# A change to a kernel

A Trainium2 kernel in raw Bass. Each change is traced through the code before it is run; then its result is given, and at the end why.

## The inputs

From the reference program:

~~~python
D_MODEL = 1024
BATCH = 1
SEQ = 256
DEPTH = 2
CHUNK = 64
N_A_LAYERS = DEPTH // 2
N_B_LAYERS = DEPTH - N_A_LAYERS
HEAD_DIM = 64
MIX_WIDTH = D_MODEL
MEM_HEADS = 4
MEM_WIDTH = MEM_HEADS * HEAD_DIM
MIXER_WIDTH = MIX_WIDTH - MEM_WIDTH
POOL_WINDOWS = (2, 4, 8, 16)
POOL_GROUPS = len(POOL_WINDOWS)
POOL_GROUP_WIDTH = MIXER_WIDTH // POOL_GROUPS
ATTN_HEADS = MIXER_WIDTH // HEAD_DIM
KV_HEADS = 4
GQA_GROUP = ATTN_HEADS // KV_HEADS
WINDOW = 128
WINDOW_CHUNKS = WINDOW // CHUNK
ROT_DIM = HEAD_DIM // 4
ROPE_THETA = 500000.0
D_FF = ((8 * D_MODEL // 3 + 127) // 128) * 128
N_MEM = 256
EPS = 1e-6
NEG_INF = -1e30
kernel_name = 'hybrid_pool_swa_sink_yoco_encoder'
_drawn_inputs = setup_inputs
def setup_inputs(seed: int = 0) -> dict:
    key = jax.random.key(seed)
    ks = jax.random.split(key, 26)
    def nrm(k, shape, fan_in):
        return jax.random.normal(k, shape, jnp.float32) * (fan_in ** -0.5)
    def gain(k, shape):
        return 1.0 + 0.05 * jax.random.normal(k, shape, jnp.float32)
    start = jax.random.randint(ks[2], (BATCH, 1), 0, 4096, dtype=jnp.int32) * CHUNK
    positions = (start + jnp.arange(SEQ, dtype=jnp.int32)[None, :]).astype(jnp.int32)
    return {
        'x': jax.random.normal(ks[0], (BATCH, SEQ, D_MODEL), jnp.float32),
        'mem': jax.random.normal(ks[1], (BATCH, N_MEM, D_MODEL), jnp.float32),
        'positions': positions,
        'ffn1_norm': gain(ks[3], (DEPTH, D_MODEL)),
        'ffn1_w_gate_up': nrm(ks[4], (DEPTH, D_MODEL, 2 * D_FF), D_MODEL),
        'ffn1_w_down': nrm(ks[5], (DEPTH, D_FF, D_MODEL), D_FF),
        'mix_norm': gain(ks[6], (DEPTH, D_MODEL)),
        'w_in': nrm(ks[7], (DEPTH, D_MODEL, MIX_WIDTH), D_MODEL),
        'w_out': nrm(ks[8], (DEPTH, MIX_WIDTH, D_MODEL), MIX_WIDTH),
        'pool_w': nrm(ks[9], (N_A_LAYERS, POOL_GROUPS, POOL_GROUP_WIDTH, POOL_GROUP_WIDTH), POOL_GROUP_WIDTH),
        'pool_scale': gain(ks[10], (N_A_LAYERS, MIXER_WIDTH)),
        'attn_q_norm': gain(ks[11], (N_B_LAYERS, HEAD_DIM)),
        'attn_sinks': 0.5 * jax.random.normal(ks[12], (N_B_LAYERS, ATTN_HEADS), jnp.float32),
        'kv_norm': gain(ks[13], (D_MODEL,)),
        'w_kv': nrm(ks[14], (D_MODEL, 2 * KV_HEADS * HEAD_DIM), D_MODEL),
        'k_norm': gain(ks[15], (HEAD_DIM,)),
        'mem_norm': gain(ks[16], (DEPTH, D_MODEL)),
        'w_mem_kv': nrm(ks[17], (DEPTH, D_MODEL, 2 * MEM_WIDTH), D_MODEL),
        'mem_q_norm': gain(ks[18], (DEPTH, HEAD_DIM)),
        'mem_k_norm': gain(ks[19], (DEPTH, HEAD_DIM)),
        'ffn2_norm': gain(ks[20], (DEPTH, D_MODEL)),
        'ffn2_w_gate_up': nrm(ks[21], (DEPTH, D_MODEL, 2 * D_FF), D_MODEL),
        'ffn2_w_down': nrm(ks[22], (DEPTH, D_FF, D_MODEL), D_FF),
    }
def setup_inputs(seed=0):
    import zlib
    import numpy as np
    out = dict(_drawn_inputs(seed))
    spreads = {}
    factors = {'attn_q_norm': 8.0,
     'attn_sinks': 8.0,
     'kv_norm': 7.912,
     'k_norm': 8.0,
     'mem_norm': 8.0,
     'mem_q_norm': 8.0,
     'mem_k_norm': 8.0}
    for name, (base, spread) in spreads.items():
        noise = np.random.default_rng([zlib.crc32(name.encode()), seed]).standard_normal(out[name].shape)
        drawn = base * np.exp(spread * noise) if base else spread * noise
        out[name] = __import__('jax').numpy.asarray(drawn.astype(out[name].dtype))
    for name, factor in factors.items():
        out[name] = (out[name] * factor).astype(out[name].dtype)
    return out
~~~

## The kernel

This version passes the check below. Parts that the changes do not touch are left out, as marked.

~~~python
from contextlib import ExitStack
import numpy as np
import concourse.bass as bass
from concourse import mybir
F32 = mybir.dt.float32
F32R = mybir.dt.float32r
I32 = mybir.dt.int32
ALU = mybir.AluOpType
ACT = mybir.ActivationFunctionType
AX = mybir.AxisListType
P = 128
D = 1024
S = 256
NT = S // P
KC = D // P
FF = ((8 * D // 3 + 127) // 128) * 128
FB = 256
STEPS = FF // FB
HD = 64
MIXER = 768
# ... lines 21 to 23 left out
MEMH = 4
GROUPS = 4
GW = MIXER // GROUPS
GC = GW // 2
WINDOWS = (2, 4, 8, 16)
# ... lines 29 to 37 left out
SUM_BANK = 0
GU_BANK = 4
# ... lines 40 to 79 left out
def column_units(name, n):
    return (UNIT[name, n], UNIT[name, 2 + n]) if name.startswith("out") else (UNIT[name, 0], UNIT[name, 1])
FOLLOWING = {name: after for (name, _), (after, _) in zip(STAGES, STAGES[1:] + [(None, 0)])}
GAIN_ROWS = [("ffn1_norm", 0, 2), ("mem_norm", 2, 2), ("mix_norm", 4, 2), ("ffn2_norm", 6, 2), ("kv_norm", 8, 1)]
GAINS = 9
FIRST_GAINS = 2
# ... lines 86 to 95 stand in the diff
HEADREADY = ["mk0", "k1", "mk1"]
HEADTS = [("mq0", 7, 1), ("mk0", 6, 0), ("k1", 6, 2), ("mk1", 1, 3)]
QUERIES = [(0, 0), (0, 1), (1, 0), (1, 1)]
QUERY_BANK = (6, 7, 1, 3)
ROUNDS = [("mem", 0, 0, MEMH, 2 * P), ("mem", 1, 0, MEMH, 2 * P),
          ("band", 0, 0, 8, P), ("band", 1, 0, 8, P), ("band", 0, 8, 4, P), ("mem", 0, 0, MEMH, 2 * P),
          ("band", 1, 8, 4, P), ("mem", 1, 0, MEMH, 2 * P)]
LAYER_ROUNDS = [(0, 2), (2, 8)]
# ... lines 104 to 131 stand in the diff
    with ExitStack() as ctx:
        def sb(name, shape, dt=F32):
            return ctx.enter_context(nc.sbuf_tensor(name, shape, dt))
        def sem(name):
            return ctx.enter_context(nc.semaphore(name))
        ps = ctx.enter_context(nc.psum_tensor("ps", [P, 8, 512], F32))
# ... lines 138 to 142 left out
        ycat = sb("ycat", [P, NT, D])
        twice_keys = ycat[:, :, 0:KVH * 2 * HD].rearrange("p t (n w d) -> p t n w d", n=KVH, w=2)
        both = sb("mainT", [P, KC, 2, S], F32R)
        tr_hi = {n: sb(f"{n}T_hi", [P, KC, S], F32R) for n in ("side", "y")}
        tr_lo = {n: sb(f"{n}T_lo", [P, KC, S], F32R) for n in ("side", "y")}
        tr_hi["main"], tr_lo["main"] = both[:, :, 0, :], both[:, :, 1, :]
        zp_hi, zp_lo = (x["y"][:, :, :].rearrange("p k t -> p (k t)")[:, 0:NT * MIXER].rearrange("p (t d) -> p t d", t=NT)
# ... lines 150 to 153 left out
        actT_lo = sb("actT_lo", [P, 2, NT, P], F32R)
        endT_hi = sb("endT_hi", [P, 2, NT, P], F32R)
# ... lines 156 to 161 stand in the diff
        mkT = sb("mkT", [P, MEMH // 2, S])
        mqT = sb("mqT", [P, MEMH // 2, S])
# ... lines 164 to 183 stand in the diff
        inv_freq = sb("inv_freq", [P, RH])
        rope = sb("rope", [P, 12, NT, RH])
# ... lines 186 to 197 left out
        sink_p = sb("sink_p", [P, 2, 8])
        den = sb("den", [P, 2, 8])
# ... lines 200 to 209 left out
        first_landed = [sem(f"first_landed{k}") for k in range(KC)]
# ... lines 211 to 226 left out
        split_lo = [[sem(f"split_lo{t}{b}") for b in range(2)] for t in range(NT)]
# ... lines 228 to 260 left out
        pool_lo_ready = sem("pool_lo_ready")
        band_ready = sem("band_ready")
# ... lines 263 to 269 stand in the diff
        probs_turned = sem("probs_turned")
        pT_ready = sem("pT_ready")
        o_done = sem("o_done")
        o_ready = sem("o_ready")
# ... lines 274 to 281 left out
        def product_done(eng, t, first_done, count, unit):
            if t == 0:
                eng.wait_ge(first_done, count)
# ... lines 285 to 301 left out
        def split_no(name):
            return SPLITS.index(name) + 1
# ... lines 304 to 335 left out
        def slots(r):
            kind, t, h0, nh, width = ROUNDS[r]
            return [(w * (nh // 2) + q, w, q, 2 * q + w) for w in range(2) for q in range(nh // 2)]
        def score_view(r):
            kind, t, h0, nh, width = ROUNDS[r]
            bank = ROUND_BANK[r]
            return ps[:, bank:bank + 2, 0:nh // 2 * width].rearrange("p w (q k) -> p w q k", k=width)
        def scale_view(r):
            kind, t, h0, nh, width = ROUNDS[r]
# ... lines 345 to 348 left out
            first = 8 * t + (4 if kind == "mem" else 0)
            return head_rs[:, HEADNORMS.index("qm1"), first:first + 4]
        def scaled_by(r):
            kind, t, h0, nh, width = ROUNDS[r]
# ... lines 353 to 357 left out
        def slot_order(x):
            return x.rearrange("p (w q) -> p w q", w=2)
# ... lines 360 to 365 stand in the diff
        block = ctx.enter_context(nc.Block())
        @block.sync
        def _(sp):
# ... lines 369 to 449 left out
            for e in range(2):
                sp.wait_ge(h_ready[1][1], 6 + e)
                cols = slice(512 + e * 256, 512 + (e + 1) * 256)
                sp.dma_start(out_dram[:, 1, cols], h[:, 1, cols]).then_inc(out_landed, 16)
            sp.wait_ge(out_landed, 16 * (2 * NT + 1))
        @block.gpsimd
        def _(pool):
            step = [0]
            def link(ins):
                step[0] += 1
                ins.then_inc(pool_step, 1)
                pool.wait_ge(pool_step, step[0])
# ... lines 462 to 468 left out
            def head_roots(entry):
                name, t = (entry, None) if isinstance(entry, str) else entry
                x = HEADNORMS.index(name)
                cols = slice(0, 8) if t is None else slice(8 * t, 8 * t + 8)
# ... lines 473 to 483 left out
            nc.gpsimd.memset(head_gain_col[HD:HD + ROT, 2:3], 1.0).then_inc(ones_ready, 1)
            nc.gpsimd.memset(head_gain_col[HD:HD + ROT, 4:5], 1.0).then_inc(ones_ready, 1)
            pool.wait_ge(ones_ready, 5)
            small = [
                (inv_freq[:, :], a["c_inv_freq"].partition_broadcast(P)),
                (pos_i[:, 0:1], a["positions"][0, 0:P].rearrange("(p o) -> p o", o=1)),
# ... lines 490 to 498 stand in the diff
                (head_gain_col[HD:P, 1:2], a["mem_q_norm"][0].rearrange("(p o) -> p o", o=1)),
                (head_gain_col[ROT:HD, 2:3], a["k_norm"][ROT:HD].rearrange("(p o) -> p o", o=1)),
                (head_gain_col[HD + ROT:P, 2:3], a["k_norm"][ROT:HD].rearrange("(p o) -> p o", o=1)),
# ... lines 502 to 511 left out
            for name, first, n in GAIN_ROWS[1:]:
                src = a[name].rearrange("l (k p) -> (l k) p", p=P) if n == 2 else a[name].rearrange("(k p) -> k p", p=P)
                row = (first - FIRST_GAINS) * KC
                pool.dma_start(gain_rows[1][row:row + n * KC, :], src).then_inc(gains_landed[1], 16)
# ... lines 516 to 521 left out
            row_roots("H2")
            head_roots("mk0")
            pool.wait_ge(consts_landed, 16 * SMALL_LOADS)
# ... lines 525 to 530 stand in the diff
            head_roots("k1")
            row_roots("H7")
# ... lines 533 to 539 left out
        def _(act):
            def high(stage, unit, j, halves=(0, 1), turn=0):
                s, c = unit
                landings = 32 if s == UNIT["ffn0", 1][0] else 0
                for b in halves:
# ... lines 545 to 549 left out
                    else:
                        for kk in (2 * b, 2 * b + 1):
                            g = WEIGHT_GAIN[stage] * KC + 4 * j + kk
                            ins = nc.scalar.activation(w_hi[s][:, kk, :], w_raw[s][:, kk, :], ACT.Copy,
                                                       scale=gain_col[:, g:g + 1])
                    ins.then_inc(hi_ready[s], 1)
            def high_first(k):
                s, _ = FIRST_UNIT[k // 4]
                act.wait_ge(first_landed[k], 16)
                nc.scalar.copy(w_hi[s][:, k % 4, :], w_raw[s][:, k % 4, :]).then_inc(hi_ready[s] if k % 2 else first_hi, 1)
# ... lines 560 to 577 left out
            def split(name, t, b):
                if name in SCALES:
                    act.wait_ge(scaled[t][b], scale_no(name, t, b))
                    src = scaled_view(t, b)
                else:
                    act.wait_ge(turned[t][b], turn_no(name))
                    src = turned_view(name, t, b)
                nc.scalar.copy(tr_hi[SPLIT_INTO.get(name, "main")][:, 4 * b:4 * b + 4, t * P:(t + 1) * P],
                               src).then_inc(split_hi[t][b], 1)
# ... lines 587 to 615 left out
            def split_gained(part):
# ... lines 617 to 620 left out
                for kk in range(2):
                    k = 2 * part + kk
                    ins = nc.scalar.activation(tr_hi["main"][:, k, P:S], first_turned_view(1, part)[:, kk, :], ACT.Copy,
                                               scale=first_gain(k))
# ... lines 625 to 695 left out
            def head_copy(y):
                name, bank, g = HEADTS[y]
                if y == 0:
                    act.wait_ge(consts_landed, 16 * SMALL_LOADS)
# ... lines 700 to 705 left out
                nc.scalar.activation(dst[:, :, :].rearrange("p n t -> p (n t)"), src, ACT.Copy,
                                     scale=head_gain_col[:, g:g + 1]).then_inc(headT_ready, 1)
# ... lines 708 to 718 left out
            def z_copy(l, n, t):
# ... lines 720 to 724 left out
                scale, src, cols = row_scale(norm, t), ps[:, z_bank(l, t, n), :], slice(n * 512, (n + 1) * 512)
# ... lines 726 to 733 left out
            def query_squares(n, t):
                i = QUERIES.index((n, t))
                act.wait_ge(z_ready, 2 * NT + i + 1)
                before = ("qa1", 0) if i == 1 else "mk1" if i == 2 else ("qm1", 0)
# ... lines 738 to 743 stand in the diff
                kind, t, h0, nh, width = ROUNDS[r]
# ... lines 745 to 751 stand in the diff
                    ins = nc.scalar.activation(probs_view(r)[:, n, :], score_view(r)[:, w, q, :], ACT.Exp,
                                               bias=neg_max[:, r % 2, n:n + 1], scale=scale_view(r)[:, head:head + 1],
                                               accum_out=den[:, r % 2, n:n + 1])
                    if q == nh // 2 - 1:
                        ins.then_inc(probs_ready, 1)
# ... lines 757 to 761 left out
            nc.scalar.copy(gain_col[:, 0:FIRST_GAINS * KC], ps[:, TR_BANK, 0:FIRST_GAINS * KC]).then_inc(gains_ready, 1)
# ... lines 763 to 812 left out
            table_of(ACT.Exp)
# ... lines 814 to 831 stand in the diff
            high_unit("ffn2", 0)
            split("H45", 0, 0)
            split("H45", 1, 0)
            high_unit("ffn2", 1)
            split("H45", 0, 1)
            for t in range(NT):
                product_done(act, t, kv_done, 1, UNIT["kv", 1])
                act.wait_ge(row_scaled, row_scaled_no("H45", t))
                nc.scalar.activation(kv_sb[:, t, :], ps[:, KV_BANK + t, :], ACT.Copy,
                                     scale=row_scale("H45", t)).then_inc(kv_ready, 1)
# ... lines 842 to 880 left out
        def _(dve):
            step_count = [0]
            def link(ins):
                step_count[0] += 1
                ins.then_inc(dve_step, 1)
                dve.wait_ge(dve_step, step_count[0])
            def low(stage, unit, j, halves=(0, 1), turn=0):
                s, c = unit
                for b in halves:
                    dve.wait_ge(hi_ready[s], (c + turn) * 2 + (b + 1))
                    if stage not in WEIGHT_GAIN:
                        ins = nc.vector.tensor_tensor(half(w_lo[s], b), half(w_raw[s], b), half(w_hi[s], b).bitcast(F32),
                                                      ALU.subtract)
                    else:
                        for kk in (2 * b, 2 * b + 1):
                            g = WEIGHT_GAIN[stage] * KC + 4 * j + kk
                            ins = nc.vector.scalar_tensor_tensor(
# ... lines 898 to 910 left out
            def scale(name, t, b):
# ... lines 912 to 919 left out
            def split(name, t, b):
                dest = SPLIT_INTO.get(name, "main")
                hi = tr_hi[dest][:, 4 * b:4 * b + 4, t * P:(t + 1) * P]
                lo = tr_lo[dest][:, 4 * b:4 * b + 4, t * P:(t + 1) * P]
                dve.wait_ge(split_hi[t][b], split_no(name))
                nc.vector.tensor_tensor(lo, scaled_view(t, b) if name in SCALES else turned_view(name, t, b),
                                        hi.bitcast(F32), ALU.subtract).then_inc(split_lo[t][b], 1)
# ... lines 927 to 943 left out
            def split_gained(part):
# ... lines 945 to 948 left out
                for kk in range(2):
                    k = 2 * part + kk
                    ins = nc.vector.scalar_tensor_tensor(
# ... lines 952 to 1089 left out
            def head_scale(name):
                v = head_view(name)
                nh = v.shape[2]
# ... lines 1093 to 1095 left out
            def turn_pairs(v, first, tiles, tmp):
                nt, nh = v.shape[1], v.shape[2]
# ... lines 1098 to 1107 left out
            def query_turn(n, t):
                i = QUERIES.index((n, t))
                dve.wait_ge(q_squared, i + 1)
                nh = 8 if n == 0 else 4
                v = query_view(n, t)[:, 0:nh * HD].rearrange("p (o n d) -> p o n d", o=1, d=HD)
                turn_pairs(v, 8, slice(t, t + 1), rot["q"]).then_inc(q_ready, 1)
            def query_sums(n, t):
# ... lines 1115 to 1117 left out
                nc.vector.tensor_reduce(head_ss[:, x, 8 * t:8 * t + 8], head_scratch.rearrange("p (n d) -> p n d", d=HD),
                                        AX.X, ALU.add).then_inc(head_summed, 1)
            def gained_tables():
                dve.wait_ge(rope_ready, 1)
                for first, i in ((0, 0), (8, 1)):
                    for place, (table, half_no) in enumerate(((6, 0), (7, 1), (6, 1), (7, 0))):
                        g = rot_gain[:, i, half_no * RH:(half_no + 1) * RH].unsqueeze(1).to_broadcast([P, NT, RH])
                        ins = nc.vector.tensor_tensor(rope[:, first + place, :, :], rope[:, table, :, :], g, ALU.mult)
                link(ins)
            def rope_tables():
                dve.wait_ge(consts_landed, 16 * SMALL_LOADS)
# ... lines 1129 to 1149 left out
                nc.vector.tensor_scalar(to_cos, to_cos, float(np.pi / 2), None, ALU.add).then_inc(angle_ready, 1)
            def maxima(r):
                kind, t, h0, nh, width = ROUNDS[r]
# ... lines 1153 to 1155 left out
                if r >= 2:
                    dve.wait_ge(probs_ready, 2 * (r - 1))
# ... lines 1158 to 1161 left out
                if kind == "band":
                    s = by_half(sinks[:, h0:h0 + nh])
                    link(nc.vector.tensor_tensor(slot_order(mx), slot_order(mx), scale_of, ALU.mult))
                    link(nc.vector.tensor_tensor(slot_order(mx), slot_order(mx), s, ALU.max))
                    nc.vector.tensor_tensor(slot_order(sink_p[:, r % 2, 0:nh]), s, slot_order(mx), ALU.subtract)
                    nc.vector.tensor_scalar(neg, mx, -1.0, None, ALU.mult).then_inc(max_ready, 1)
# ... lines 1168 to 1176 stand in the diff
                for b in range(2):
# ... lines 1178 to 1187 stand in the diff
                dve.wait_ge(o_done, 2 * (r + 1))
                nc.vector.tensor_tensor(
                    ycat[:, t, base:base + nh * HD].rearrange("p (q w d) -> p q w d", w=2, d=HD),
                    ps[:, ROUND_BANK[r], 0:nh * HD].rearrange("p (q w d) -> p q w d", w=2, d=HD),
                    den[:, r % 2, 0:nh].rearrange("p (w q) -> p q w", w=2).unsqueeze(3).to_broadcast([P, nh // 2, 2, HD]),
                    ALU.mult).then_inc(o_ready, 1)
# ... lines 1194 to 1243 left out
            low_first(4)
            low_first(5)
# ... lines 1246 to 1259 stand in the diff
                dve.wait_ge(z_ready, Z_ORDER.index((0, n)) * NT + t + 1)
                nc.vector.scalar_tensor_tensor(out=zp_lo[:, t, cols], in0=ps[:, z_bank(0, t, n), 0:cols.stop - cols.start],
                                               scalar=row_scale("H2", t), in1=zp_hi[:, t, cols].bitcast(F32),
                                               op0=ALU.mult, op1=ALU.subtract).then_inc(pool_lo_ready, 1)
# ... lines 1264 to 1276 left out
            pool_low(1, 1)
            low_unit("out0", 0)
# ... lines 1279 to 1296 stand in the diff
            ffn(1, "H3", "H45", rope_tables)
            scale("H45", 0, 0)
# ... lines 1299 to 1309 left out
            def keys():
                dve.wait_ge(kv_ready, NT)
                nc.vector.tensor_copy(v_mixed[0:CHUNK, :], kv_sb[0:CHUNK, 1, 256:512]).then_inc(mixed_ready, 1)
                nc.vector.tensor_copy(v_mixed[CHUNK:P, :], kv_sb[CHUNK:P, 0, 256:512]).then_inc(mixed_ready, 1)
# ... lines 1314 to 1370 left out
        def _(pe):
# ... lines 1372 to 1402 left out
            def long_product(units, k, fb, j, tokens=slice(0, S), start=False, stop=False):
                cols = slice(j * FB + fb * P, j * FB + (fb + 1) * P)
# ... lines 1405 to 1482 left out
            def product(units, turn, t, dst, src, split_name, wait_src, hook=None, chunks=range(KC)):
                for k in chunks:
                    s, c = units[k // 4]
                    kk = k % 4
                    if hook is not None:
                        hook(k)
                    if wait_src and kk == 0:
                        pe.wait_ge(split_lo[t][k // 4], split_no(split_name))
                    if t == 0 and kk % 2 == 0:
                        pe.wait_ge(lo_ready[s], (c + turn) * 2 + (kk // 2 + 1))
                    mm = three(dst, tr_hi[src][:, k, t * P:(t + 1) * P], tr_lo[src][:, k, t * P:(t + 1) * P],
                               w_hi[s][:, kk, :], w_lo[s][:, kk, :], k == 0, k == KC - 1)
                    if t == NT - 1 and kk % 2 == 1:
                        mm.then_inc(weights_used[s], 1)
                return mm
# ... lines 1498 to 1507 left out
            def ffn(f, norm, after, first_hook=None):
# ... lines 1509 to 1607 left out
                def last_halves():
                    s, _ = UNIT[name, "end"]
                    for e in range(2):
                        cols = slice(e * 256, (e + 1) * 256)
# ... lines 1612 to 1653 left out
            def turn_heads(y):
                name, bank, _ = HEADTS[y]
# ... lines 1656 to 1658 left out
                else:
                    pe.wait_ge(head_ready, HEADREADY.index(name) + 1)
# ... lines 1661 to 1676 left out
                mm.then_inc(q_turned, 1)
            def scores(r):
# ... lines 1679 to 1686 stand in the diff
                            rows = slice(w * HD, (w + 1) * HD)
                            qs = mqT[rows, q, :] if r < LAYER_ROUNDS[0][1] else qT[rows, NHA // 2 + q, :]
# ... lines 1689 to 1692 left out
                    pair = []
                    for w in range(2):
                        rows = slice(w * HD, (w + 1) * HD)
# ... lines 1696 to 1710 left out
                            mm.then_inc(score_done, 1)
            def turn_probs(r):
# ... lines 1713 to 1723 stand in the diff
                    last = n == nh - 1
                    if q == 0:
                        pe.wait_ge(pT_ready, 2 * r + w + 1)
                    dst = ps[:, ROUND_BANK[r], head * HD:(head + 1) * HD]
                    if kind == "mem":
                        v = mkv_sb[:, :, 256 + head * HD:256 + (head + 1) * HD]
                        for b in range(2):
                            j = (2 * n + b) * P
                            for i in range(2):
                                tokens = slice(i * CHUNK, (i + 1) * CHUNK)
                                mm = pe.matmul(dst[tokens, :], pT[:, r % 2, j + i * CHUNK:j + (i + 1) * CHUNK], v[:, b, :],
                                               start=(b == 0), stop=(b == 1))
                                if last and b == 1:
                                    mm.then_inc(o_done, 1)
                        continue
                    g = (h0 + head) // GQA * HD
                    v = kv_sb[:, t, 256 + g:256 + g + HD]
                    turned_probs = pT[:, r % 2, n * P:(n + 1) * P]
                    early = pe.matmul(dst[0:CHUNK, :], turned_probs[:, 0:CHUNK], v if t == 0 else v_mixed[:, g:g + HD],
                                      start=True, stop=True)
                    late = pe.matmul(dst[CHUNK:P, :], turned_probs[:, CHUNK:P], v, start=True, stop=True)
                    if last:
                        early.then_inc(o_done, 1)
                        late.then_inc(o_done, 1)
# ... lines 1748 to 1774 stand in the diff
            def turning(after, **at):
                def hook(k):
# ... lines 1777 to 1790 left out
            def end_tile(name):
                def hook(k):
# ... lines 1793 to 1802 left out
            pe.transpose(ps[:, TR_BANK, 0:FIRST_GAINS * KC], gain_rows[0],
                         ident[0:FIRST_GAINS * KC, 0:FIRST_GAINS * KC]).then_inc(gains_turned, 1)
# ... lines 1805 to 1813 left out
            def memory_heads(k):
                if k == 3:
                    pe.wait_ge(mkv_ready, NT)
                    turn_heads(0)
# ... lines 1818 to 1824 stand in the diff
            z0a = ("z0a", "main", "H2")
            projection(*z0a, z_bank(0, 0, 0), z_done, 0, memory_heads)
            projection(*z0a, z_bank(0, 1, 0), z_done, 1, memory_scores)
# ... lines 1828 to 1852 stand in the diff
            projection("kv", "y", "K45", KV_BANK, kv_done, 0, late_tile("H45"))
            projection("kv", "y", "K45", KV_BANK + 1, kv_done, 1)
            ffn(2, "H45", "H7")
            def late_and_keys(k):
                late_tile("H7")(k)
# ... lines 1858 to 1876 left out
            def second_values(k):
                if k == 3:
                    turn_probs(3)
                    pe.wait_ge(mixed_ready, 2)
# ... lines 1881 to 1887 stand in the diff
                    turn_query(1, 0)
            z1a, z1b = ("z1a", "main", "H7"), ("z1b", "main", "H7")
            mkv1 = ("mkv1", "side", "M")
            projection(*z1a, z_bank(1, 0, 0), z_done, 0, late_and_keys)
            projection(*z1a, z_bank(1, 1, 0), z_done, 1)
            projection(*mkv1, SUM_BANK, mkv_done, 0, first_queries)
# ... lines 1894 to 1900 stand in the diff
            scores(5)
# ... lines 1902 to 1904 left out
            def part_10(k):
# ... lines 1906 to 1909 left out
                elif k == 2:
                    pe.wait_ge(qT_ready, 4)
# ... lines 1912 to 1918 stand in the diff
                if k == 2:
                    turn_probs(6)
            def end_00(k):
                if k == 4:
                    turn_probs(7)
                    values(6)
                elif k == 7:
# ... lines 1926 to 1932 stand in the diff
            out_part(1, 1, 0, 0, part_10)
            pe.wait_ge(split_lo[0][1], split_no("Y1"))
            out_part(1, 1, 1, 0, part_11)
            attention_out_ends("H8", end_00, end_01)
            ffn(3, "H8", None, end_tile("H8"))
# ... lines 1938 to 1955 left out
~~~

## The check

Each version is built for the chip and then run in the instruction-level simulator with its race detector on. The run must end, and the outputs must be finite and agree with the reference within bounds. A version can fail by a data race, a semaphore race, a deadlock, NaN or inf, wrong values, a read of memory that it has not written, or a refusal by the build. The simulator fills memory that was never written with NaN and refuses most reads of bytes that still belong to an earlier tile.

## Change 1, to the kernel above

~~~diff
--- before.py
+++ after.py
@@ -86,10 +86,10 @@
 WEIGHT_GAIN = {"mkv0": 2, "mkv1": 3}
 SPLIT_GAIN = {"H0": 0, "H45": 1, "H2": 4, "H7": 5, "H3": 6, "H8": 7, "K45": 8}
 SUMS = ["H0", "M", "H2", "H3", "H45", "H7", "H8"]
-TURNS = ["H0", "M", "H2", "Y0", "H3", "H45", "H7", "Y1", "H8"]
+TURNS = ["H0", "M", "H2", "H3", "H45", "H7", "Y1", "H8"]
 SCALES = ["H0", "H2", "H3", "K45", "H45", "H7", "H8"]
-SPLITS = ["H0", "M", "H2", "Y0", "H3", "K45", "H45", "H7", "Y1", "H8"]
-SPLIT_INTO = {"M": "side", "Y0": "y", "Y1": "y", "K45": "y"}
+SPLITS = ["H0", "M", "H2", "H3", "K45", "H45", "H7", "Y1", "H8"]
+SPLIT_INTO = {"M": "side", "Y1": "y", "K45": "y"}
 STEP_OF = {"H0": 0, "H2": 1, "H3": 2, "H45": 3, "H7": 4, "H8": 5}
 HEADNORMS = ["mk0", "mq0", "k1", "mk1", "qa1", "qm1"]
 HEADSUMS = ["mk0", "mq0", "k1", ("qa1", 0), ("qa1", 1), "mk1", ("qm1", 0), ("qm1", 1)]
@@ -104,28 +104,30 @@
 Z_ORDER = [(0, 1), (0, 0), (1, 0), (1, 1)]
 POOL_PAIRS = (3, 0, 1, 2)
 ROUND_BANK = (6, 4, 4, 6, 4, 6, 4, 6)
-TURN_BANK = {("H0", 0, 1): 0, ("H0", 1, 1): 2, ("Y0", 0, 0): 0, ("Y0", 0, 1): 1, ("Y0", 1, 0): 2, ("Y0", 1, 1): 3,
+TURN_BANK = {("H0", 0, 1): 0, ("H0", 1, 1): 2,
           ("Y1", 0, 0): 0, ("Y1", 0, 1): 3, ("Y1", 1, 0): 2, ("Y1", 1, 1): 7}
-SMALL_LOADS = 23
+SMALL_LOADS = 27
+EARLY = max(WINDOWS)
+POOL_CHUNKS = MIXER // P
+PAIR_OF = {g: (3 * (g // 2) + g % 2, 3 * (g // 2) + g % 2 + 1) for g in range(GROUPS)}
+POOL_OUT = (0, 2, 1, 3, 5, 4)
+POOL_OUT_DONE = (2, 2, 4, 6, 6, 8)
+POOL_OUT_BANK = (SUM_BANK, SUM_BANK + 2, SUM_BANK + 1, GU_BANK + 1, SUM_BANK + 3, GU_BANK + 3)
 SOFT = 1024
 def shape_constants():
     ident = np.eye(P, dtype=np.float32)
     t = np.arange(S)
     band = np.zeros((S, GROUPS, S), np.float32)
-    inv_count = np.zeros((S, GROUPS), np.float32)
     for g, w in enumerate(WINDOWS):
         count = np.minimum(t + 1, w)
         inside = (t[:, None] <= t[None, :]) & (t[:, None] > t[None, :] - w)
-        band[:, g, :] = inside.astype(np.float32)
-        band[t, g, t] -= count.astype(np.float32)
-        inv_count[:, g] = (1.0 / count).astype(np.float32)
+        band[:, g, :] = (inside / count - (t[:, None] == t[None, :])).astype(np.float32)
     expo = -np.arange(0, ROT, 2, dtype=np.float32) / np.float32(ROT)
     inv_freq = (500000.0 ** expo.astype(np.float64)).astype(np.float32)
     return {
         "c_ident": ident,
         "c_band0": np.ascontiguousarray(band[0:P]),
         "c_band1": np.ascontiguousarray(band[P:S, :, P:S]),
-        "c_inv_count": np.ascontiguousarray(inv_count.reshape(NT, P, GROUPS).transpose(1, 0, 2)),
         "c_inv_freq": inv_freq,
     }
 def encoder_kernel(nc, a, out):
@@ -156,6 +158,7 @@
         endT_lo = sb("endT_lo", [P, 2, NT, P], F32R)
         band0_r = [x[:, :, :, :].rearrange("p g t n -> p g (t n)") for x in (actT_hi, actT_lo)]
         band1_r = endT_hi[:, :, :, :].rearrange("p c t n -> p (c t) n")
+        band0_rest = endT_lo[:, 0, 0, 0:GROUPS * EARLY].rearrange("p (g t) -> p g t", g=GROUPS)
         kv_sb = sb("kv_sb", [P, NT, 512])
         mkv_sb = sb("mkv_sb", [P, NT, 512])
         kT = sb("kT", [P, KVH, S])
@@ -164,20 +167,19 @@
         shared = sb("shared", [P, 3840])
         band0 = shared[:, 0:1024].rearrange("p (g t) -> p g t", g=GROUPS)
         band1 = shared[:, 1024:1536].rearrange("p (g t) -> p g t", g=GROUPS)
-        pool_w = shared[0:GC, 1536:3072].rearrange("p (g c d) -> p g c d", g=GROUPS, c=2)
-        pool_scale = shared[:, 3072:3840]
+        pool_w = shared[:, 1536:1536 + POOL_CHUNKS * GW].rearrange("p (k d) -> p k d", d=GW)
+        pool_scale = shared[:, 3072:3072 + POOL_CHUNKS]
         qT = shared[:, 0:8 * S].rearrange("p (n t) -> p n t", n=8)
         probs = sb("probs", [P, 2, SOFT])
         pT = sb("pT", [P, 2, SOFT])
         gain_rows = [pT[0:FIRST_GAINS * KC, 0, 0:P], pT[0:(GAINS - FIRST_GAINS) * KC, 0, P:2 * P]]
         squares = probs[:, 1, :]
         rs_rows = pT[:, 1, 0:S]
-        pooledT = [kv_sb[0:GC, :, :].rearrange("p t n -> p (t n)").rearrange("p (c t) -> p c t", c=8),
-                   kT[0:GC, :, :].rearrange("p h t -> p (h t)").rearrange("p (c t) -> p c t", c=8)]
+        kv_chunks = kv_sb[:, :, :].rearrange("p t n -> p (t n)").rearrange("p (k t) -> p k t", t=S)
+        pooledT = [kv_chunks[:, k, :] if k < 4 else kT[:, k - 4, :] for k in range(POOL_CHUNKS)]
         ident = sb("ident", [P, P])
         v_mixed = sb("v_mixed", [P, KVH * HD])
         head_gain_col = sb("head_gain_col", [P, 6])
-        inv_count = sb("inv_count", [P, NT, GROUPS])
         rot_gain = sb("rot_gain", [P, 2, ROT])
         sinks = sb("sinks", [P, NHA])
         pos_i = sb("pos_i", [P, NT], I32)
@@ -263,7 +265,9 @@
         pooled_done = sem("pooled_done")
         pooled_ready = sem("pooled_ready")
         pool_y_done = sem("pool_y_done")
-        pool_y_ready = sem("pool_y_ready")
+        y_hi_ready = sem("y_hi_ready")
+        y_lo_ready = sem("y_lo_ready")
+        probs_scaled = sem("probs_scaled")
         score_done = sem("score_done")
         max_ready = sem("max_ready")
         probs_ready = sem("probs_ready")
@@ -360,6 +364,16 @@
         def probs_view(r):
             kind, t, h0, nh, width = ROUNDS[r]
             return probs[:, r % 2, 0:nh * width].rearrange("p (n k) -> p n k", n=nh)
+        def output_no(r):
+            return r + 1 - LAYER_ROUNDS[0][1]
+        def pool_rows(g, c):
+            if g % 2 == c:
+                return slice(0, P)
+            return slice(0, HD) if c == 1 else slice(HD, P)
+        def pool_out(k):
+            return ps[:, POOL_OUT_BANK[k], 0:S]
+        def memory_out(t):
+            return ps[:, ROUND_BANK[t], 0:2 * P].rearrange("p (k t) -> p k t", k=2)
         def z_bank(l, t, n):
             return (SUM_BANK + t + 2 * (1 - n)) if l == 0 else (GU_BANK if n == 0 else SUM_BANK + 2) + t
         x_dram = a["x"][0].rearrange("(t p) d -> p t d", p=P)
@@ -490,9 +504,9 @@
                 (pos_i[:, 1:2], a["positions"][0, P:S].rearrange("(p o) -> p o", o=1)),
                 (band0, a["c_band0"]),
                 (band1, a["c_band1"]),
-                (inv_count[:, :, :], a["c_inv_count"]),
-                (pool_w, a["pool_w"][0].rearrange("g (c p) d -> p g c d", p=GC)),
-                (pool_scale, a["pool_scale"][0].partition_broadcast(P)),
+                (pool_w, a["pool_w"][0].rearrange("g c d -> (g c) d").rearrange("(k p) d -> p k d", p=P)),
+                *((pool_scale[:, k:k + 1], a["pool_scale"][0, k * P:(k + 1) * P].rearrange("(p o) -> p o", o=1))
+                  for k in range(POOL_CHUNKS)),
                 (head_gain_col[0:HD, 0:1], a["mem_k_norm"][0].rearrange("(p o) -> p o", o=1)),
                 (head_gain_col[HD:P, 0:1], a["mem_k_norm"][0].rearrange("(p o) -> p o", o=1)),
                 (head_gain_col[0:HD, 1:2], a["mem_q_norm"][0].rearrange("(p o) -> p o", o=1)),
@@ -525,6 +539,10 @@
             for i in range(2):
                 nc.gpsimd.tensor_copy(band0_r[i], band0[:, 2 * i:2 * i + 2, :]).then_inc(band_ready, 1)
             nc.gpsimd.tensor_copy(band1_r, band1).then_inc(band_ready, 1)
+            pool.wait_ge(band_ready, 2)
+            for i in range(2):
+                nc.gpsimd.tensor_tensor(band0_rest[:, 2 * i:2 * i + 2, :], band0[:, 2 * i:2 * i + 2, 0:EARLY],
+                                        band0_r[i][:, :, 0:EARLY].bitcast(F32), ALU.subtract).then_inc(band_ready, 1)
             head_roots("mq0")
             row_roots("H3")
             row_roots("H45")
@@ -738,6 +756,14 @@
                 if i > 0:
                     act.wait_ge(head_summed, head_no(before))
                 nc.scalar.activation(head_scratch, query_view(n, t), ACT.Square).then_inc(q_squared, 1)
+            def memory_high(t):
+                act.wait_ge(o_done, 2 * (t + 1))
+                nc.scalar.copy(tr_hi["y"][:, POOL_CHUNKS:KC, t * P:(t + 1) * P], memory_out(t)).then_inc(y_hi_ready, 1)
+            def pool_high(i):
+                k = POOL_OUT[i]
+                act.wait_ge(pool_y_done, POOL_OUT_DONE[i])
+                nc.scalar.activation(tr_hi["y"][:, k, :], pool_out(k), ACT.Copy,
+                                     scale=pool_scale[:, k:k + 1]).then_inc(y_hi_ready, 1)
             def table_of(function):
                 nc.scalar.activation(table_scratch[:, :], table_scratch[:, :], function)
             def exponentials(r):
@@ -745,7 +771,8 @@
                 act.wait_ge(max_ready, r + 1)
                 if r >= 2:
                     act.wait_ge(probs_turned, 2 * (r - 1))
-                    act.wait_ge(o_ready, r - 1)
+                if r - 2 >= LAYER_ROUNDS[1][0]:
+                    act.wait_ge(o_ready, output_no(r - 2))
                 if kind == "band":
                     nc.scalar.activation(sink_p[:, r % 2, 0:nh], sink_p[:, r % 2, 0:nh], ACT.Exp)
                 for n, w, q, head in slots(r):
@@ -814,18 +841,19 @@
             exponentials(0)
             exponentials(1)
             z_copy(0, 0, 1)
-            for i, c in enumerate(POOL_PAIRS):
+            for i, g in enumerate(POOL_PAIRS):
                 act.wait_ge(pooled_done, i + 1)
-                pair = ps[0:GC, SUM_BANK + i, :].rearrange("p (c t n) -> p c t n", c=2, t=NT)
-                for t in range(NT):
-                    nc.scalar.copy(pooledT[t][:, 2 * c:2 * c + 2, :], pair[:, :, t, :]).then_inc(pooled_ready, 1)
+                for c, k in enumerate(PAIR_OF[g]):
+                    rows = pool_rows(g, c)
+                    nc.scalar.copy(pooledT[k][rows, :],
+                                   ps[rows, SUM_BANK + i, c * S:(c + 1) * S]).then_inc(pooled_ready, 1)
             high_unit("out0", 1)
+            memory_high(0)
+            memory_high(1)
+            for i in range(POOL_CHUNKS):
+                pool_high(i)
             high_unit("out0", 2)
             table_of(ACT.Silu)
-            split("Y0", 0, 0)
-            split("Y0", 0, 1)
-            split("Y0", 1, 0)
-            split("Y0", 1, 1)
             high_unit("out0", 3)
             pool_split_out("ffn1", "H3")
             ffn(1, "H3", "H45", sines)
@@ -1168,9 +1196,23 @@
                 else:
                     nc.vector.scalar_tensor_tensor(out=slot_order(neg), in0=slot_order(mx), scalar=-1.0, in1=scale_of,
                                                    op0=ALU.mult, op1=ALU.mult).then_inc(max_ready, 1)
-            def probs_copy(r):
+            def reciprocals(r):
                 kind, t, h0, nh, width = ROUNDS[r]
                 dn = den[:, r % 2, 0:nh]
+                dve.wait_ge(probs_ready, 2 * r + 2)
+                if kind == "band":
+                    link(nc.vector.tensor_tensor(dn, dn, sink_p[:, r % 2, 0:nh], ALU.add))
+                link(nc.vector.reciprocal(dn, dn))
+            def probs_scale(r):
+                kind, t, h0, nh, width = ROUNDS[r]
+                reciprocals(r)
+                for b in range(2):
+                    n = slice(b * nh // 2, (b + 1) * nh // 2)
+                    nc.vector.tensor_tensor(probs_view(r)[:, n, :], probs_view(r)[:, n, :],
+                                            den[:, r % 2, n].unsqueeze(2).to_broadcast([P, nh // 2, width]),
+                                            ALU.mult).then_inc(probs_scaled, 1)
+            def turned_copy(r):
+                kind, t, h0, nh, width = ROUNDS[r]
                 if r >= 2:
                     dve.wait_ge(o_done, 2 * (r - 1))
                 part = nh * width // 2
@@ -1178,10 +1220,9 @@
                     dve.wait_ge(probs_turned, 2 * r + b + 1)
                     nc.vector.tensor_copy(pT[:, r % 2, b * part:(b + 1) * part],
                                           ps[:, ROUND_BANK[r] + b, 0:part]).then_inc(pT_ready, 1)
-                dve.wait_ge(probs_ready, 2 * r + 2)
-                if kind == "band":
-                    link(nc.vector.tensor_tensor(dn, dn, sink_p[:, r % 2, 0:nh], ALU.add))
-                link(nc.vector.reciprocal(dn, dn))
+            def probs_copy(r):
+                turned_copy(r)
+                reciprocals(r)
             def output(r):
                 kind, t, h0, nh, width = ROUNDS[r]
                 base = h0 * HD + (MIXER if kind == "mem" else 0)
@@ -1246,14 +1287,18 @@
             low_first(6)
             low_first(7)
             ffn(0, "H0", "H2")
-            def pool_output(t):
-                for g in range(GROUPS):
-                    dve.wait_ge(pool_y_done, t + 1)
-                    nc.vector.scalar_tensor_tensor(
-                        out=ycat[:, t, g * GW:(g + 1) * GW],
-                        in0=ps[:, SUM_BANK + 2 * t + g // 2, (g % 2) * GW:(g % 2 + 1) * GW],
-                        scalar=inv_count[:, t, g:g + 1], in1=pool_scale[:, g * GW:(g + 1) * GW],
-                        op0=ALU.mult, op1=ALU.mult).then_inc(pool_y_ready, 1)
+            def memory_low(t):
+                cols = slice(t * P, (t + 1) * P)
+                dve.wait_ge(y_hi_ready, t + 1)
+                nc.vector.tensor_tensor(tr_lo["y"][:, POOL_CHUNKS:KC, cols], memory_out(t),
+                                        tr_hi["y"][:, POOL_CHUNKS:KC, cols].bitcast(F32),
+                                        ALU.subtract).then_inc(y_lo_ready, 1)
+            def pool_split_low(i):
+                k = POOL_OUT[i]
+                dve.wait_ge(y_hi_ready, NT + i + 1)
+                nc.vector.scalar_tensor_tensor(out=tr_lo["y"][:, k, :], in0=pool_out(k), scalar=pool_scale[:, k:k + 1],
+                                               in1=tr_hi["y"][:, k, :].bitcast(F32), op0=ALU.mult,
+                                               op1=ALU.subtract).then_inc(y_lo_ready, 1)
             def pool_low(n, t):
                 cols = slice(0, 512) if n == 0 else slice(512, MIXER)
                 dve.wait_ge(row_scaled, row_scaled_no("H2", t))
@@ -1279,18 +1324,16 @@
             maxima(0)
             maxima(1)
             pool_low(0, 0)
+            probs_scale(0)
+            probs_scale(1)
             pool_low(0, 1)
-            probs_copy(0)
-            probs_copy(1)
-            output(0)
+            turned_copy(0)
+            turned_copy(1)
             low_unit("out0", 1)
-            pool_output(0)
-            pool_output(1)
-            split("Y0", 0, 0)
-            split("Y0", 0, 1)
-            output(1)
-            split("Y0", 1, 0)
-            split("Y0", 1, 1)
+            memory_low(0)
+            memory_low(1)
+            for i in range(POOL_CHUNKS):
+                pool_split_low(i)
             low_unit("out0", 2)
             low_unit("out0", 3)
             pool_split_out("ffn1", "H3")
@@ -1679,8 +1722,9 @@
                 kind, t, h0, nh, width = ROUNDS[r]
                 dst = score_view(r)
                 if r >= 2:
-                    pe.wait_ge(o_ready, r - 1)
-                    pe.wait_ge(probs_ready, 2 * (r - 1))
+                    if r - 2 >= LAYER_ROUNDS[1][0]:
+                        pe.wait_ge(o_ready, output_no(r - 2))
+                    pe.wait_ge(pT_ready, 2 * (r - 1))
                 for q in range(nh // 2):
                     if kind == "mem":
                         for w in range(2):
@@ -1713,11 +1757,23 @@
                 kind, t, h0, nh, width = ROUNDS[r]
                 blocks = nh * width // P // 2
                 for b in range(2):
-                    pe.wait_ge(probs_ready, 2 * r + b + 1)
+                    pe.wait_ge(probs_scaled if r < LAYER_ROUNDS[0][1] else probs_ready, 2 * r + b + 1)
                     for j in range(blocks):
                         c = (b * blocks + j) * P
                         mm = pe.transpose(ps[:, ROUND_BANK[r] + b, j * P:(j + 1) * P], probs[:, r % 2, c:c + P], ident[:, :])
                     mm.then_inc(probs_turned, 1)
+            def memory_values(t):
+                for q in range(2):
+                    if q == 0:
+                        pe.wait_ge(pT_ready, 2 * t + 2)
+                    for b in range(2):
+                        for w in range(2):
+                            v = mkv_sb[:, b, 256 + (2 * q + w) * HD:256 + (2 * q + w + 1) * HD]
+                            j = (2 * (2 * w + q) + b) * P
+                            mm = pe.matmul(memory_out(t)[w * HD:(w + 1) * HD, q, :], v, pT[:, t, j:j + P],
+                                           start=b == 0, stop=b == 1)
+                            if (q, b) == (1, 1):
+                                mm.then_inc(o_done, 1)
             def values(r):
                 kind, t, h0, nh, width = ROUNDS[r]
                 for n, w, q, head in slots(r):
@@ -1748,27 +1804,35 @@
             def turn_y(l, t, b):
                 turn(f"Y{l}", ycat, t, b)
             def pooled():
-                pe.wait_ge(band_ready, 3)
+                pe.wait_ge(band_ready, 5)
                 for i, g in enumerate(POOL_PAIRS):
                     pe.wait_ge(pool_lo_ready, NT if i == 0 else 2 * NT)
-                    for c in (2 * g, 2 * g + 1):
-                        dst = ps[0:GC, SUM_BANK + i, (c % 2) * S:(c % 2 + 1) * S]
-                        cols = slice(c * GC, (c + 1) * GC)
-                        pe.matmul(dst, zp_hi[:, 0, cols], band0_r[g // 2][:, g % 2, :], start=True, stop=False)
-                        pe.matmul(dst, zp_lo[:, 0, cols], band0_r[g // 2][:, g % 2, :], start=False, stop=False)
+                    near, reach = band0_r[g // 2][:, g % 2, :], P + WINDOWS[g]
+                    for c, k in enumerate(PAIR_OF[g]):
+                        dst = ps[:, SUM_BANK + i, c * S:(c + 1) * S]
+                        cols = slice(k * P, (k + 1) * P)
+                        pe.matmul(dst, zp_hi[:, 0, cols], near, start=True, stop=False)
+                        pe.matmul(dst[:, 0:reach], zp_lo[:, 0, cols], near[:, 0:reach], start=False, stop=False)
+                        pe.matmul(dst[:, 0:EARLY], zp_hi[:, 0, cols], band0_rest[:, g, :], start=False, stop=False)
                         pe.matmul(dst[:, P:S], zp_hi[:, 1, cols], band1_r[:, g, :], start=False, stop=False)
                         mm = pe.matmul(dst[:, P:S], zp_lo[:, 1, cols], band1_r[:, g, :], start=False, stop=True)
                     mm.then_inc(pooled_done, 1)
-            def pool_products(t):
-                pe.wait_ge(pooled_ready, 4 * NT)
-                for g in range(GROUPS):
-                    dst = ps[:, SUM_BANK + 2 * t + g // 2, (g % 2) * GW:(g % 2 + 1) * GW]
-                    for c in range(2):
-                        mm = pe.matmul(dst, pooledT[t][:, 2 * g + c, :], pool_w[:, g, c, :],
-                                       start=(c == 0), stop=(c == 1))
-                mm.then_inc(pool_y_done, 1)
+            def pool_products(first):
+                low, high = slice(0, HD), slice(HD, P)
+                k0, k1, k2 = first, first + 1, first + 2
+                def part(k, rows, cols, dst, start=False, stop=False):
+                    return pe.matmul(dst, pool_w[rows, k, cols], pooledT[k][rows, :], start=start, stop=stop)
+                everything = slice(0, P)
+                part(k0, everything, slice(0, P), pool_out(k0), start=True)
+                part(k2, everything, slice(HD, GW), pool_out(k2), start=True)
+                part(k1, low, slice(0, P), pool_out(k0), stop=True).then_inc(pool_y_done, 1)
+                part(k1, high, slice(HD, GW), pool_out(k2), stop=True).then_inc(pool_y_done, 1)
+                part(k0, everything, slice(P, GW), pool_out(k1)[low, :], start=True)
+                part(k2, everything, slice(0, HD), pool_out(k1)[high, :], start=True)
+                part(k1, low, slice(P, GW), pool_out(k1)[low, :], stop=True).then_inc(pool_y_done, 1)
+                part(k1, high, slice(0, HD), pool_out(k1)[high, :], stop=True).then_inc(pool_y_done, 1)
             def out_part(l, t, n, j, hook=None):
-                mm = product(column_units(f"out{l}", n), 0, t, ps[:, SUM_BANK + 2 * t + n, :], "y", f"Y{l}", True, hook,
+                mm = product(column_units(f"out{l}", n), 0, t, ps[:, SUM_BANK + 2 * t + n, :], "y", f"Y{l}", l == 1, hook,
                              range(4 * j, 4 * j + 4))
                 if t == 0 and j == 1:
                     mm.then_inc(sum_done, 1)
@@ -1818,7 +1882,7 @@
                 elif k == 6:
                     turn_heads(1)
             def memory_scores(k):
-                if k == 2:
+                if k == 0:
                     pe.wait_ge(headT_ready, 2)
                     scores(0)
                     scores(1)
@@ -1828,25 +1892,17 @@
             turn_probs(0)
             turn_probs(1)
             pooled()
-            values(0)
+            memory_values(0)
+            memory_values(1)
+            pe.wait_ge(pooled_ready, 2 * GROUPS)
             pool_products(0)
-            pool_products(1)
-            pe.wait_ge(pool_y_ready, GROUPS)
-            pe.wait_ge(o_ready, 1)
-            turn_y(0, 0, 0)
-            turn_y(0, 0, 1)
-            values(1)
-            pe.wait_ge(pool_y_ready, NT * GROUPS)
-            turn_y(0, 1, 0)
-            def last_turn(k):
-                if k == 2:
-                    pe.wait_ge(o_ready, 2)
-                    turn_y(0, 1, 1)
-            out_part(0, 0, 0, 0, last_turn)
-            pe.wait_ge(split_lo[0][1], split_no("Y0"))
+            pool_products(3)
+            def first_chunks(k):
+                pe.wait_ge(y_lo_ready, NT + POOL_OUT.index(k) + 1)
+            out_part(0, 0, 0, 0, first_chunks)
             out_part(0, 0, 1, 0)
             out_part(0, 1, 0, 0)
-            pe.wait_ge(split_lo[1][1], split_no("Y0"))
+            pe.wait_ge(y_lo_ready, NT + POOL_CHUNKS)
             out_part(0, 1, 1, 0)
             pool_out_ends("H3")
             ffn(1, "H3", "H45", end_tile("H3"))
@@ -1881,7 +1937,7 @@
                     values(2)
                     turn_heads(3)
                 elif k == 5:
-                    pe.wait_ge(o_ready, 3)
+                    pe.wait_ge(o_ready, output_no(2))
                     turn_y(1, 0, 0)
                     values(3)
                     pe.wait_ge(headT_ready, 4)
@@ -1894,7 +1950,7 @@
             projection(*mkv1, SUM_BANK + 1, mkv_done, 1, first_scores)
             projection(*z1b, z_bank(1, 0, 1), z_done, 0, first_values)
             projection(*z1b, z_bank(1, 1, 1), z_done, 1, second_values)
-            pe.wait_ge(o_ready, 4)
+            pe.wait_ge(o_ready, output_no(3))
             turn_y(1, 1, 0)
             pe.wait_ge(qT_ready, 3)
             scores(4)
@@ -1912,7 +1968,7 @@
                     scores(6)
                     values(5)
                 elif k == 3:
-                    pe.wait_ge(o_ready, 6)
+                    pe.wait_ge(o_ready, output_no(5))
                     turn_y(1, 0, 1)
                     scores(7)
             def part_11(k):
@@ -1926,7 +1982,7 @@
                     values(7)
             def end_01(k):
                 if k == 5:
-                    pe.wait_ge(o_ready, 8)
+                    pe.wait_ge(o_ready, output_no(7))
                     turn_y(1, 1, 1)
             out_part(1, 0, 0, 0)
             out_part(1, 0, 1, 0, part_01)
~~~

### Trace

1. The diff in order.
 - `TURNS`, `SPLITS`, `SPLIT_INTO`, `TURN_BANK` lose Y0.
 - `SMALL_LOADS` goes 23 to 27; new pool tables; `c_inv_count` is gone and the band carries 1/count.
 - `band0_rest` is placed in endT_lo; `pool_w`, `pool_scale`, `pooledT` are re-laid.
 - Semaphores `y_hi_ready`, `y_lo_ready`, `probs_scaled` replace `pool_y_ready`.
 - The gpsimd loads and the band residual change.
 - ACT gains `memory_high` and `pool_high`; exponentials' o_ready wait changes; pooled copies change.
 - DVE gains `probs_scale`, `turned_copy`, `memory_low`, `pool_split_low`; `pool_output` and the Y0 splits go.
 - PE: `scores` waits, `turn_probs`, `memory_values`, `pooled`, `pool_products`, out_part, the hook at k == 0, and o_ready numbers.

2. Load count. Removed: inv_count 1, pool_scale 1. Added: 6 scale columns. pool_w stays 1. 23 - 2 + 6 = 27. pool_w is [768,192] as [128,6,192], columns 1536 to 2688 of `shared`; scale occupies 3072 to 3078. ACT waits `consts_landed` in `head_copy(0)`; PE gets it through `band_ready`, issued after gpsimd's own consts wait; DVE through `y_hi_ready`. Closed.

3. Band arithmetic. Column t holds 1/count minus the diagonal. For t >= 16 the values are powers of two or w-1 over w, short mantissas. Only t < 16 needs a residual, and `band0_rest` covers 16 columns per group, 64 floats. Row 127 reaches column 127 + w - 1, below `reach` = 128 + w. The band1 rows have full counts. The dropped term is zp_lo times residual, second order. Closed.

4. Could gpsimd subtract before its copies land? `pool.wait_ge(band_ready, 2)` follows three copies on one queue. Each Q7 core works in order and an instruction completes when all eight do, so a value of 2 means the first two. PE waits for 5. endT_lo's earlier ffn users finish before the H2 sums that `row_roots("H2")` follows; that chain is in left-out lines, but it is the one endT_hi relies on for `band1_r`, with the same matmuls reading both.

5. Pool chunks. PAIR_OF: g0 (0,1), g1 (1,2), g2 (3,4), g3 (4,5). `pool_rows`: g0 chunk 0 whole, chunk 1 low; g1 chunk 1 high, chunk 2 whole; likewise 3, 4, 5. Channels 0-191 are chunk 0 plus the low half of 1, which agrees. First trip g3 reads columns 512 to 767, needing only the n=1 lows: pool_lo_ready 2. Eight copies, PE waits 2*GROUPS = 8. Each c begins with start over all 256 columns; c=1's start clears bits after c=0 is complete, leaving its data, as the Trainium skill's PSUM page says. pooledT lives in kv_sb chunks 0-3 and kT rows 0-1, and only copied rows are read.

6. `pool_products(0)`. Output 0: d 0:128 from chunk 0 and 1-low. Output 2 is channels 256-383, d 64:192, from 2 and 1-high. Output 1 low is d 128:192; high is d 0:64. All agree. Increments 2 then 4 (6, 8 for first=3) match POOL_OUT_DONE (2,2,4,6,6,8) for outputs 0,2,1,3,5,4.

7. Do different row tiles collide in a bank? Low and high of chunk 1 go to banks 0 and 1 the first time. The second time both go to bank 2, but to partitions 0-63 and 64-127. The Trainium skill's PSUM page puts the measured collision in one bank × quadrant, and its zero region per quadrant; the quadrants are disjoint, so starts do not clear each other. Its quoted AWS sentence is stricter (same bank), so this access keeps some risk.

8. Banks 5 and 7 hold outputs 3 and 5. Earlier content is turned probabilities; `memory_values(1)` waits pT_ready 4, so DVE has copied both rounds. Banks 0-3: pooled_ready 8. Memory outputs use banks 6 and 4 alone. ACT and DVE meet on a bank only in sequence: DVE's low waits y_hi_ready t+1, then 3 to 8.

9. Is zp overwritten early? zp takes flat 0 to 1535 of tr["y"], exactly chunks 0-5; `memory_high` writes chunks 6 and 7. `pool_high` follows pool_y_done, issued after every pooled matmul, whose operands are read by then.

10. `memory_values`: block index 2*(2w+q)+b matches slot n = 2w+q, head 2q+w, lands on partitions 64w of chunk 6+q. That is the MIXER + head*64 order. Two increments per t; `memory_high(t)` waits 2(t+1). The probabilities are divided beforehand: `probs_scale` follows the linked reciprocal and PE waits probs_scaled 2r+b+1.

11. Output product. `first_chunks`: k=0 waits 3, k=1 waits 5, k=2 waits 4, k=3 waits 6. Bank 0 is overwritten after output 0's low (3); bank 1 after output 2 (4); bank 2 after output 1 (5); bank 3 after 8, which covers output 4. Later use of banks 4 to 7 also follows 8. `wait_src` is false for l=0, so `split_no("Y0")` is never evaluated there; `pool_out_ends` is left out.

12. Layer 1 counts. output_no(2)=1, (3)=2, (5)=4, (7)=6, the old 3, 4, 6, 8 less two. Round 4 waits output 1 and pT_ready 6; round 2 waits pT_ready 2. For den[:,0], exponentials(2) waits probs_turned 2, which follows probs_scaled, hence DVE's reads. Closed.

13. Circular waits. DVE: pool_low(0,0), scale 0, 1, pool_low(0,1), copies. ACT: exponentials 0, 1, then z_copy(0,0,1). PE: scores, z product, turns, pooled. probs_scale needs only exponentials; turned_copy needs turn_probs, which needs scales; pooled needs pool_low(0,1), queued before the copies. No cycle. The score hook at k == 0 waits headT_ready 2 two chunks earlier; whether ACT's head copies wait on weights_used from those chunks stands in lines left out.

14. Weighing. SBUF shrinks by inv_count; operands are legal, with one PSUM input per DVE operation. The riskiest new access is output 1's shared bank, closed by disjoint quadrants and `POOL_OUT_DONE` 4 and 8; second is the earlier head wait. Nothing printed leads to a failure, so the forecast is a pass.

Verdict before the run: it passes the check (chance of passing: 80 in 100).

### Result

The version passed the check. It also gave the right result on a Trainium2 chip.

## Why change 1 passed

A near version failed with a data race:

~~~text
PsumBankConflict: PSUM bank conflict (core 0): PE WRITE(ps) and the earlier PE WRITE(ps) both use PSUM bank 7, partitions 0-31, and nothing orders them: the earlier instruction is PE instruction #1266 and engine PE is only synchronized with PE instructions through #1246. PSUM collision: two Tensor Engine matmuls from different row tiles (stationary operands at SBUF partitions 64 and 0, tiling mode 64x128) write the same PSUM bank quadrant (partitions 0-127 and 0-127) without ordering. The PE array runs different row tiles of one tiling mode concurrently; on trn2 this is NRT error 1004 (PSUM_COLLISION) at 4 or more fp32 columns per matmul and silently wrong sums at 1-2 columns.
[cut]
~~~

From that version to this one:

~~~diff
--- before.py
+++ after.py
@@ -113,5 +113,5 @@
 POOL_OUT = (0, 2, 1, 3, 5, 4)
 POOL_OUT_DONE = (2, 2, 4, 6, 6, 8)
-POOL_OUT_BANK = (GU_BANK + 1, GU_BANK + 3, SUM_BANK + 3)
+POOL_OUT_BANK = (SUM_BANK, SUM_BANK + 2, SUM_BANK + 1, GU_BANK + 1, SUM_BANK + 3, GU_BANK + 3)
 SOFT = 1024
 def shape_constants():
@@ -372,6 +372,5 @@
             return slice(0, HD) if c == 1 else slice(HD, P)
         def pool_out(k):
-            bank = POOL_OUT_BANK[k // 2]
-            return ps[:, bank, (k % 2) * S:(k % 2 + 1) * S]
+            return ps[:, POOL_OUT_BANK[k], 0:S]
         def memory_out(t):
             return ps[:, ROUND_BANK[t], 0:2 * P].rearrange("p (k t) -> p k t", k=2)
~~~

The easiest place to break was `pool_products`: a `k1` chunk is read in two halves, `low` at partitions 0-63 and `high` at 64-127, so its matmuls use different row tiles. Nothing in that function waits between matmuls.

The near version had `bank = POOL_OUT_BANK[k // 2]`, so outputs 2 and 3 shared `GU_BANK + 3`, bank 7. The likely pair is `part(k1, high, slice(HD, GW), pool_out(k2), stop=True)` of `pool_products(0)`, stationary operand at partition 64, and `part(k1, low, slice(0, P), pool_out(k0), stop=True)` of `pool_products(3)`, at partition 0. Both cover partitions 0-127 with a 64x128 tile, as the message says. Disjoint columns do not help.

Now `return ps[:, POOL_OUT_BANK[k], 0:S]` gives outputs 0 to 5 banks 0, 2, 1, 5, 3, 7. Output 2 is in bank 1 and output 3 in bank 5. Outputs 1 and 4 still take both halves into one bank, but at `[low, :]` and `[high, :]`, disjoint quadrants.

The rule is in the message and in the Trainium skill's PSUM page: different row tiles of one mode must not write one bank × quadrant unordered. The page also quotes AWS's wider wording, any same bank; the version ran right on the chip.

The trace in hindsight. Step 7 decided it: it asked the row-tile question and closed it by separate banks and, for output 1, disjoint quadrants. It compared only matmuls of one call, whereas the near failure likely spans `pool_products(0)` and `pool_products(3)`; step 8's banks 5 and 7 for outputs 3 and 5 supply the rest, without that comparison being made. Step 14 ranked output 1's bank first; the near run points to outputs 2 and 3. The result settles step 7's doubt over output 1's bank for this kernel, step 13's open head wait, and step 4's endT_lo reuse, the last two resting on left-out lines; step 11 also left `pool_out_ends` unseen.

To carry over. When matmuls contract half-partition slices, list for each PSUM bank and quadrant the start partitions of every stationary operand written there, across successive calls too; two outputs at different columns of one bank are not kept apart.
